# A change to a kernel

A Trainium2 kernel in raw Bass. Each change is traced through the code before it is run; then its result is given, and at the end why.

## The inputs

From the reference program:

~~~python
D_MODEL = 1024
BATCH = 1
SEQ = 512
DEPTH = 2
DEC_BATCH = 8
DEC_SEQ = 1
PAST_LEN = 4096
PAGE_SIZE = 128
MLA_HEADS = 8
Q_RANK = 384
KV_RANK = 256
NOPE_DIM = 64
ROPE_DIM = 32
V_DIM = 64
MLA_WIDTH = MLA_HEADS * V_DIM
ROPE_THETA = 10000.0
Q_BLOCK = 128
GMLP_GROUPS = 8
GMLP_CHUNK = 128
GMLP_WIDTH = 512
GMLP_GDIM = GMLP_WIDTH // GMLP_GROUPS
GLA_HEADS = 4
GLA_DK = 64
GLA_DV = 128
GLA_KW = GLA_HEADS * GLA_DK
GLA_VW = GLA_HEADS * GLA_DV
GLA_GATE_RANK = 16
GLA_TAU = 16.0
GLA_CHUNK = 64
N_BRANCH = 3
D_FF = ((8 * D_MODEL // 3 + 255) // 256) * 256
IN_SPLITS = (Q_RANK, KV_RANK, ROPE_DIM, GMLP_WIDTH, GMLP_WIDTH, GLA_KW, GLA_KW, GLA_VW,
             GLA_GATE_RANK, GLA_VW, N_BRANCH * D_MODEL)
D_IN = sum(IN_SPLITS)
kernel_name = 'hybrid_mla_gmlp_gla_decoder_step'
~~~

The reference program's inputs, by name, type and shape:

~~~text
x_prompt: float32 [1, 512, 1024]
x_sample: float32 [8, 1, 1024]
cache_ckv: float32 [2, 320, 128, 256]
cache_krope: float32 [2, 320, 128, 32]
state_gla: float32 [2, 8, 4, 64, 128]
page_table: int32 [8, 32]
g_mix: float32 [2, 1024]
w_in: float32 [2, 1024, 6320]
g_q: float32 [2, 384]
w_uq: float32 [2, 384, 8, 96]
g_kv: float32 [2, 256]
w_uk: float32 [2, 256, 8, 64]
w_uv: float32 [2, 256, 8, 64]
g_v: float32 [2, 512]
b_v: float32 [2, 512]
w_s: float32 [2, 8, 128, 128]
b_s: float32 [2, 8, 128]
w_a2: float32 [2, 16, 256]
b_a: float32 [2, 256]
g_gla: float32 [2, 128]
w_pa: float32 [2, 512, 1024]
w_pb: float32 [2, 512, 1024]
w_pc: float32 [2, 512, 1024]
w_o: float32 [2, 1024, 1024]
g_ffn: float32 [2, 1024]
w_gu: float32 [2, 1024, 5632]
w_down: float32 [2, 2816, 1024]
g_final: float32 [1024]
~~~

## The kernel

This version passes the check below. Parts that the changes do not touch are left out, as marked.

~~~python
import numpy as np
from contextlib import ExitStack
import concourse.bass as bass
from concourse import mybir
F32, F32R, BF16, I32 = mybir.dt.float32, mybir.dt.float32r, mybir.dt.bfloat16, mybir.dt.int32
ALU, ACT, AX = mybir.AluOpType, mybir.ActivationFunctionType, mybir.AxisListType
D, TP, TS, DEPTH, DEC = 1024, 512, 8, 2, 8
T, HT = TP + TS, (TP + TS) // 2
KD = D // 128
PAGE, NPG = 128, 32
H, QR, KVR, NOPE, ROPE = 8, 384, 256, 64, 32
GW, GH, GV = 512, 4, 128
DFF = 2816
KF = DFF // 128
C_Q, C_KV, C_KR, C_U, C_V = 0, 384, 640, 672, 1184
C_GQ, C_GK, C_GV, C_GA, C_GG, C_GATE = 1696, 1952, 2208, 2720, 2736, 3248
SC = float((NOPE + ROPE) ** -0.5)
NEG = -1e30
LEVELS = [16, 8, 4, 2, 1, 32, 64]
POFF = {3: 0, 0: 512, 2: 640, 1: 1024}
TOFF = {0: 0, 1: 512, 3: 896, 2: 1024}
G_MIX, G_Q, G_KV, G_V, B_V, B_A, G_GLA, G_FFN, G_FIN = 0, 8, 11, 13, 17, 21, 23, 24, 32
# ... lines 23 to 39 stand in the diff
    inv = np.power(np.float32(10000.0), -np.arange(16, dtype=np.float32) * np.float32(2.0) / np.float32(32.0)).astype(np.float32)
    ang = (pos[None, :] * inv[:, None]).astype(np.float32)
    cos, sin = np.cos(ang), np.sin(ang)
    cos2, sin2 = np.concatenate([cos, cos]), np.concatenate([-sin, sin])
    one = np.ones((64, T), np.float32)
    rot = np.concatenate([one, cos2, sin2, cos2, sin2, one, cos2, cos2, cos2, cos2, sin2, sin2, sin2, sin2])
    rot = rot.reshape(4, 128, T).transpose(1, 0, 2).reshape(128, 4 * T)
    i = np.arange(128)
    ident = np.eye(128)
# ... lines 49 to 77 left out
def host_slab(name, v, l):
# ... lines 79 to 103 left out
    if name == "ga":
# ... lines 105 to 126 left out
def laid_out(v):
# ... lines 128 to 140 left out
    uk = v["w_uk"].reshape(DEPTH, KVR, 4, 128).transpose(0, 2, 3, 1)
# ... lines 142 to 161 left out
    def mark(self, key, event=None, by=1):
        sem = self.sem(key)
        self.count[key] += by
        self.last = (key, self.count[key])
        if event is not None:
            layer = -1 if event.split()[0] in ("raw", "whi", "wlo") else self.layer
            assert (layer, event) not in self.at, event
            self.at[layer, event] = self.last
        return sem, by
    def same(self, event, other):
        self.at[self.layer, event] = self.at[self.layer, other]
    def upto(self, event, layer=None):
        if not self.known:
            return self.sem("pages_loaded"), 16
        layer = self.layer if layer is None else layer
        key, value = self.known[layer, event] if (layer, event) in self.known else self.known[-1, event]
        return self.sem(key), value
# ... lines 179 to 181 left out
def plan():
    groups, slabs, narrow = [], [], set()
    def lin(*names):
        for n in names:
            groups.append(n)
            slabs.append((n, n))
    lin("ckv0")
    groups.append("n1")
    lin("ckv1", "krA")
    groups.append("nkv")
    lin("krB", "cq0", "cq1", "cq2")
    groups.extend(["nq", "v01", "v23", "smpT"])
# ... lines 194 to 197 left out
    def scores(h):
        groups.extend([f"s{h}a", f"s{h}b"])
    lin("v0", "q0", "q1")
    key(0)
    lin("v1")
    scores(0)
    lin("q2", "v2")
    for h in range(8):
# ... lines 206 to 210 left out
        if h in PROMPT_FILLERS:
            lin(PROMPT_FILLERS[h])
        else:
            groups.extend({4: ["bm"], 5: ["ql"], 7: ["bv", "Sn"]}[h])
# ... lines 215 to 217 left out
        if h + 3 < 8:
            lin(f"q{h + 3}")
    groups.extend(["K0", "o7"])
    wide = len(groups)
    for n, name in enumerate(KEY_FILLERS):
        lin(name)
        groups.extend(f"K{w // 4}" for w in range(KEY_START[n], KEY_START[n + 1]) if w % 4 == 0)
        if n == 2:
            groups.extend(["vt01", "vt23"])
        if n == 4:
            groups.extend([f"mx{i}" for i in range(4)])
    groups.extend(["at", "as"])
    lin("g10")
    groups.extend(["pn", "pt0n", "O"])
    for c in range(8):
        if c < 7:
            groups.append(f"pt{c + 1}n")
# ... lines 235 to 240 stand in the diff
    lin("g01")
    between = (["oh", "Ks0"], ["P00", "Us0"], ["Ks1", "g02", "os0"], ["P01", "Us1"], ["g03", "os1"], ["P02"], ["g04"])
    for n, names in enumerate(between):
        groups.extend([f"L{2 * n}", f"L{2 * n + 1}"])
        for name in names:
            (lin if name[0] in "gP" else groups.append)(name)
    groups.extend(["Kt0", "Kt1"])
    lin("P03")
    groups.extend(["U0", "U1"])
    lin("g05")
    groups.append("oc0")
    lin("P04")
    groups.extend(["no00", "no01", "oc1"])
    lin("g06")
    groups.extend(["no10", "no11"])
    lin("P05", "g07", "P06", "P07", "g20", "g21")
    for m in range(8):
        lin(f"P2{m}")
        if m < 6:
            lin(f"g2{m + 2}")
    lin(*[f"wo{m}" for m in range(8)])
    for f in range(KF):
        lin(f"gt{f}")
        if f == 0:
            groups.append("n2")
        lin(f"up{f}")
    for m in range(8):
        groups.append(f"dn{m}")
        slabs.extend((f"dn{m}{i}", f"dn{m}") for i in range(3))
# ... lines 270 to 281 left out
def places(groups, narrow):
    at, before, held, turn = {}, {}, {}, 0
    first, used = {}, [-3, -3, -2, -2, -4, -4, -1, -1]
    for n, g in enumerate(groups):
# ... lines 286 to 289 left out
        elif g in ("pn", "O"):
# ... lines 291 to 295 left out
        elif g in ("mx1", "mx3"):
# ... lines 297 to 310 left out
        before[g] = sorted({held[b] for b in banks if b in held}, key=groups.index)
# ... lines 312 to 328 left out
def trunk(nc, a, known):
    groups, slabs, narrow = plan()
    first_bank, before, ahead = places(groups, narrow)
    si = {n: i for i, (n, _) in enumerate(slabs)}
    NS = len(slabs)
    stack = ExitStack()
    with stack:
        S = Signals(nc, stack, known)
        mark, upto, own = S.mark, S.upto, S.own
        cursor = [(nc.sbuf_base + 31) // 32 * 32]
        top = [0]
        def sb(name, shape, dt=F32):
            size = int(np.prod(shape[1:])) * mybir.dt.size(dt)
            t = nc.alloc_sbuf_tensor_at(name, shape, dt, offset=cursor[0])
            cursor[0] += (size + 31) // 32 * 32
            top[0] = max(top[0], cursor[0])
            return t
        x_at = cursor[0]
        xT = sb("xT", [128, KD, T])
        hh, hl = sb("hh", [128, KD, T], F32R), sb("hl", [128, KD, T], F32R)
        raw_at = cursor[0]
        raw = [sb(f"raw{i}", [128, 1024]) for i in range(RAW_RING)]
        cursor[0] = raw_at
# ... lines 352 to 357 left out
        var, rs0, rs = sb("var", [128, T]), sb("rs0", [128, T]), sb("rs", [128, T])
# ... lines 359 to 369 left out
        cursor[0] = x_at
        brh[1], brl[1] = sb("hbh", [128, 4, T], F32R), sb("hbl", [128, 4, T], F32R)
        cursor[0] = x_at
        brh[0], brl[0] = sb("hah", [128, 4, T], F32R), sb("hal", [128, 4, T], F32R)
        cursor[0] = fixed
        oa = sb("oa", [128, 4, TP])
        kx_most = sb("kx_most", [128, 7, KCOL])
        mix_at = fixed + 16640
        cursor[0] = mix_at
        macc = sb("macc", [128, KD, T])
        after_acc = cursor[0]
        cursor[0] = mix_at
# ... lines 382 to 388 left out
        cursor[0] = after_acc
# ... lines 390 to 415 left out
        cursor[0] = mix_at
        wukT = sb("wukT", [128, 4, 2, 128])
        cursor[0] = mix_at + 4160
        kx_last = sb("kx_last", [128, 1, KCOL])
        cursor[0] = mix_at + 6240
        vtok = sb("vtok", [128, 4, 512])
        assert cursor[0] <= after_acc
        cursor[0] = tail_at
        wsT = sb("wsT", [128, 8, 128])
        bsb, w00 = sb("bsb", [128, 4, 128]), sb("w00", [128, 4])
        cursor[0] = tail_at
# ... lines 427 to 429 left out
        cursor[0] = sample_at
        wuvf = sb("wuvf", [128, 2, 512])
        Oacc, OT = sb("Oacc", [128, KVR]), sb("OT", [128, 2, 128])
        assert cursor[0] <= queries_at
        cursor[0] = queries_at
        qlz = sb("qlz", [128, 6, DEC, 32])
        ring_at = cursor[0]
        kpg = [sb(f"kpg{i}", [128, 4, 2, KCOL]) for i in range(K_SLOTS)]
        after_ring = cursor[0]
        assert ring_at + 4 * 8 * KCOL <= after_queries and cursor[0] <= after_heads
        cursor[0] = ring_at
        vpg = [sb(f"vpg{i}", [128, 4, KVR]) for i in range(V_SLOTS)]
        pT = [sb("pT0", [128, 4, 128])]
        pTn = sb("pTn", [8, 128])
        assert cursor[0] <= after_ring
        cursor[0] = queries_at
# ... lines 446 to 451 stand in the diff
        pT.append(sb("pT1", [128, 4, 128]))
        ysm = sb("ysm", [128, 4, TS])
        sgs = [sb(f"sg{i}", [128, 2, T]) for i in range(2)]
        ga = sb("ga", [17, T])
        efs, ebl = sb("efs", [128, 2, TS]), sb("ebl", [128, 2, 4])
        mxs, lc = sb("mxs", [128, 9]), sb("lc", [128, 9])
        nms, rec = sb("nms", [128, 2]), sb("rec", [128, 4])
        wa2 = sb("wa2", [17, 256])
        zsm = sb("zsm", [128, 2, 2 * TS])
        assert cursor[0] <= tail_at, (cursor[0], tail_at)
        cursor[0] = fixed
# ... lines 463 to 465 left out
        assert cursor[0] <= mix_at
        cursor[0] = after_acc
        brh[2], brl[2] = sb("hch", [128, 4, T], F32R), sb("hcl", [128, 4, T], F32R)
        after_c = cursor[0]
        cursor[0] = sq_at
        ztok, stok = sb("ztok", [128, 4, 256]), sb("stok", [128, 4, 256])
        assert cursor[0] <= var_at
        cursor[0] = sq_at
        kvs = sb("kvs", [8, 3, 128])
        cursor[0] = var_at
        bts = [sb(f"bt{p}", [128, TP]) for p in range(2)]
        assert cursor[0] <= var_at + 4160
        cursor[0] = queries_at
        S0, S1 = sb("S0", [128, DEC, 128]), sb("S1", [128, DEC, 128])
        assert cursor[0] <= after_c
        cursor[0] = after_c
# ... lines 482 to 489 left out
        cursor[0] = after_ring
# ... lines 491 to 496 left out
        cursor[0] = ring_at + 4 * 1024 * V_SLOTS
        assert after_c + 5 * 4096 <= cursor[0]
        Salls = [sb("Sall0", [128, 5, 128])]
        cursor[0] = after_ring
        Salls.append(sb("Sall1", [128, 5, 128]))
        cursor[0] = mix_at
        mh = sb("mh", [128, KD, T], F32R)
        cursor[0] = after_c
        ml = sb("ml", [128, KD, T], F32R)
        cursor[0] = fixed
# ... lines 507 to 512 left out
        def pair(g, n=HT):
            s = first_bank[g]
            return PS[:, s:s + 2, 0:n]
        def halves(ap):
            return ap.rearrange("p (a b) -> p a b", a=2)
# ... lines 518 to 524 left out
        def wait_slab_used(eng, who, i):
# ... lines 526 to 528 left out
            eng.wait_ge(*upto(f"pe {last}" if is_last else f"read {name}", l))
# ... lines 530 to 554 left out
        def _(dve):
# ... lines 556 to 558 left out
            def weights(i):
                while split[0] <= min(max(S.layer, 0) * NS + i + AHEAD, DEPTH * NS - 1):
                    k = split[0]
                    n = slab_columns(slabs[k % NS][0])
                    s = k % RAW_RING
                    dve.wait_ge(*upto(f"whi {k}"))
                    dve.tensor_tensor(wl[s][:, 0:n], raw[s][:, 0:n], wh[k % W_RING][:, 0:n].bitcast(F32), ALU.subtract).then_inc(*mark("w_low_ready", f"wlo {k}"))
                    split[0] += 1
# ... lines 567 to 572 left out
            def rsqrt(c, width, eps, out):
                dve.wait_ge(*upto(f"pe {c}"))
                dve.wait_ge(*own())
                dve.tensor_scalar(halves(var[:, :]), pair(c), 1.0 / width, eps, ALU.mult, ALU.add).then_inc(*mark("var_ready", f"free {c}"))
# ... lines 577 to 603 left out
            def evac(g, dst, src, e=None):
                dve.wait_ge(*upto(f"pe {g}"))
                dve.tensor_copy(dst, src).then_inc(*mark("dve_evac", e or f"free {g}"))
# ... lines 607 to 619 left out
            for k in range(8):
                dve.wait_ge(*upto(f"x in {k}"))
                y = scaled_row(xT, k, G_MIX, "h", -1)
                if prev is not None:
                    lo(f"h{k - 1}", [(hl[:, k - 1, :], prev[:, :], hh[:, k - 1, :])])
# ... lines 625 to 627 left out
            lo("h7", [(hl[:, 7, :], prev[:, :], hh[:, 7, :])])
# ... lines 629 to 634 left out
            for l in range(DEPTH):
                S.enter(l)
                def low_rank(n, dst):
                    weights(si[n])
                    dve.wait_ge(*upto(f"pe {n}"))
                    dve.tensor_tensor(halves(dst), pair(n), halves(rs[:, :]), ALU.mult).then_inc(*mark("dve_evac", f"free {n}"))
                weights(si["ckv0"])
                rsqrt("n1", D, 1e-6, rs)
# ... lines 643 to 647 left out
                dve.tensor_tensor(halves(krt[:, :]), pair("krA"), halves(rotk[:, 0, :]), ALU.mult).then_inc(*mark("dve_evac", "free krA"))
                rsqrt("nkv", KVR, 1e-6, var)
# ... lines 650 to 652 left out
                dve.tensor_tensor(halves(krot[:, :]), pair("krB"), halves(rotk[:, 1, :]), ALU.mult).then_inc(*mark("dve_evac", "free krB"))
# ... lines 654 to 658 left out
                dve.tensor_tensor(krot[:, :], krot[:, :], rs[:, :], ALU.mult).then_inc(*mark("value_ready", "krot"))
# ... lines 660 to 665 left out
                for i, g in enumerate(("v01", "v23")):
                    lo(g, [(vl[:, 2 * i:2 * i + 2, :], pair(g, 512), vh[:, 2 * i:2 * i + 2, :])])
# ... lines 668 to 671 left out
                dve.tensor_copy(smp[0:8, 256:288], bank("smpT")[0:8, 256 + 64:256 + 96]).then_inc(*mark("dve_evac", "free smpT"))
                dve.tensor_copy(kn[:, 0:2, :], ckvf[:, :, TP:T])
                dve.tensor_copy(kn[:, 2, :], krot[:, TP:T]).then_inc(*mark("dve_evac", "kn"))
                normed(3, lambda k: cqf[:, k, :], G_Q, cqh, cql, "cqn")
                def queries(h):
# ... lines 677 to 680 left out
                    dve.tensor_tensor(halves(y[:, :]), pair(f"q{h}"), halves(rot[:, e, :]), ALU.mult).then_inc(*mark("value_ready", f"y q{h}"))
                    dve.wait_ge(*upto(f"y q{h}"))
                    dve.wait_ge(*own())
                    dve.tensor_copy(qsf[:, h, :], y[:, TP:T]).then_inc(*mark("dve_evac", f"qs {h}"))
# ... lines 685 to 713 left out
                def turned(h, half):
                    if half == "a":
                        lo(f"pt{h}a", [(PTl[:, 0:1024].rearrange("p (a b) -> p a b", a=2), pair(f"pt{h}a", 512),
# ... lines 717 to 719 left out
                def centred():
                    dve.wait_ge(*upto("pe bm"))
                    dve.wait_ge(*upto("v summed"))
                    for i in range(4):
                        ins = dve.scalar_tensor_tensor(halves(vf[:, i, :]), pair("bm"), -1.0 / GW, halves(vf[:, i, :]),
                                                       ALU.mult, ALU.add)
                        ins.then_inc(*mark("value_ready", f"vc {i}" if i < 3 else "free bm"))
                def latent_queries():
# ... lines 728 to 738 left out
                    ins.then_inc(*mark("dve_evac", "free ql"))
# ... lines 740 to 748 left out
                for h in range(8):
# ... lines 750 to 763 left out
                    elif h == 7:
                        dve.wait_ge(*upto("pe Sn"))
                        dve.tensor_tensor(sn8[:, :], bank("Sn")[:, 0:8], newm[:, 0:8], ALU.add).then_inc(*mark("dve_evac", "free Sn"))
# ... lines 767 to 779 left out
                def key_maximum(n):
                    dve.wait_ge(*upto(f"free K{n}"))
                    dve.tensor_reduce(mxs[:, n:n + 1], scs[:, 512 * n:512 * n + 512], AX.X, ALU.max).then_inc(*mark("dve_evac", f"max K{n}"))
                def spatial():
                    dve.wait_ge(*upto("u scaled"))
                    pend = []
                    for i in range(4):
# ... lines 787 to 791 left out
                        dve.tensor_tensor(y[:, 0:TP].rearrange("p (c t) -> p c t", c=4),
                                          bank(f"mx{i}").rearrange("p (c t) -> p c t", c=4),
                                          bsb[:, i, :].unsqueeze(1).broadcast_to([128, 4, 128]), ALU.add).then_inc(*mark("dve_evac", f"free mx{i}"))
# ... lines 795 to 801 left out
                for n, name in enumerate(KEY_FILLERS):
# ... lines 803 to 807 left out
                    if name == "ga":
                        dve.memset(ga[:, :], 1.0).then_inc(*mark("dve_step"))
                        dve.wait_ge(*own())
                        dve.wait_ge(*upto("pe ga"))
                        dve.tensor_tensor(halves(ga[0:16, :]), pair("ga")[0:16], halves(rs[0:16, :]), ALU.mult).then_inc(*mark("dve_evac", "free ga"))
                    elif name[:2] == "gq":
                        dve.wait_ge(*upto("ha kept"))
                        dve.wait_ge(*upto(f"pe {name}"))
                        dve.scalar_tensor_tensor(halves(gqs[int(name[2])][:, :]), pair(name), 0.125, halves(rs[:, :]), ALU.mult, ALU.mult).then_inc(*mark("dve_evac", f"free {name}"))
                    else:
                        p, e = int(name[2]), int(name[-1])
                        if name == "gv00":
                            dve.wait_ge(*upto("read K11"))
                        dst = {"gk": gks[p][:, :], "gv": gvs[p][:, e, :], "gg": sgs[p][:, e, :]}[name[:2]]
                        dve.wait_ge(*upto(f"pe {name}"))
                        dve.tensor_tensor(halves(dst), pair(name), halves(rs[:, :]), ALU.mult).then_inc(*mark("dve_evac", f"free {name}"))
                    if n == 3:
                        dve.wait_ge(*upto("act uf"))
                        for i in range(4):
                            ins = dve.tensor_tensor(uf[:, i, :], uf[:, i, :], rs[:, :], ALU.mult)
                        ins.then_inc(*mark("dve_step", "u scaled"))
                    if n == 2:
                        dve.wait_ge(*upto("out ckv"))
                        dve.wait_ge(*upto("out kr"))
                        for k, g in enumerate(("vt01", "vt23")):
                            evac(g, vtok[:, 2 * k:2 * k + 2, :], pair(g, 512))
# ... lines 834 to 839 left out
                def gate(j, m):
# ... lines 841 to 844 left out
                    dve.tensor_tensor(halves(gsig[m % 2][:, :]), pair(f"g{j}{m}"), halves(rs[:, :]), ALU.mult).then_inc(*mark("gate_scaled", f"gate {j}{m}"))
                def merged(j, m):
                    dve.wait_ge(*upto(f"sig {j}{m}"))
                    dve.wait_ge(*upto(f"pe P{j}{m}"))
                    if j == 1:
                        dve.tensor_tensor(halves(macc[:, m, :]), pair(f"P1{m}"), halves(gsig[m % 2][:, :]), ALU.mult).then_inc(*mark("dve_evac", f"free P1{m}"))
                        return
                    dve.wait_ge(*own())
                    dve.tensor_tensor(halves(gtmp[:, :]), pair(f"P{j}{m}"), halves(gsig[m % 2][:, :]), ALU.mult).then_inc(*mark("dve_evac", f"free P{j}{m}"))
# ... lines 854 to 857 left out
                dve.tensor_scalar(ztok[:, :, :].rearrange("p (a c) d -> p a (c d)", a=2), pair("at", 512), 0.0, None, ALU.min).then_inc(*mark("value_ready", "zmin"))
# ... lines 859 to 892 left out
                for c in range(8):
                    if c:
                        gate(1, c)
                    if c < 7:
                        if c:
                            dve.wait_ge(*upto(f"read V{8 * c - 1}"))
# ... lines 899 to 910 left out
                        for i in range(3):
                            difference(i)
                    if c == 6:
                        dve.wait_ge(*upto("pe pt6n"))
                        for i in range(2):
                            decayed(i)
                            difference(i + 3)
                    if c == 7:
                        for i in (2, 3):
# ... lines 920 to 925 stand in the diff
                dve.tensor_reduce(rec[:, 0:1], lc[:, :], AX.X, ALU.add).then_inc(*mark("dve_step"))
                dve.wait_ge(*own())
                dve.reciprocal(rec[:, 1:2], rec[:, 0:1]).then_inc(*mark("dve_step"))
                dve.wait_ge(*own())
                dve.tensor_scalar(rec[:, 2:4], newm[:, 8:10], rec[:, 1:2], None, ALU.mult).then_inc(*mark("dve_step"))
                dve.wait_ge(*own())
                dve.wait_ge(*upto("pe O"))
                dve.tensor_scalar(Oacc[:, :], bank("O")[:, 0:256], rec[:, 2:3], None, ALU.mult).then_inc(*mark("dve_step"))
                dve.wait_ge(*own())
                dve.scalar_tensor_tensor(Oacc[:, :], bank("O")[:, 256:512], rec[:, 3:4], Oacc[:, :], ALU.mult, ALU.add).then_inc(*mark("dve_evac", "free O"))
                def sample_output():
# ... lines 937 to 941 left out
                    ins.then_inc(*mark("dve_evac", "free oh"))
                    lo("ysm", [(brl[0][:, :, TP:T], ysm[:, :, :], brh[0][:, :, TP:T])])
                def sample_state(p):
# ... lines 945 to 953 left out
                    ins.then_inc(*mark("dve_evac", f"free Us{p}"))
# ... lines 955 to 960 left out
                def near(i):
# ... lines 962 to 964 left out
                    dve.copy_predicated(ATd[p][:, :, :, :], lev[:, n, :].bitcast(I32).unsqueeze(1).unsqueeze(1).broadcast_to([128, 2, 4, 32]),
                                        pair(f"L{i}", 128).rearrange("p a (c t) -> p a c t", c=4)).then_inc(*mark("dve_evac", f"free L{i}"))
# ... lines 967 to 970 left out
                for p in range(2):
                    dve.wait_ge(*upto(f"pe D{p}"))
                    dve.tensor_tensor(ATd[p][:, :, :, :], pair(f"D{p}", 128).rearrange("p a (c t) -> p a c t", c=4),
                                      lev[:, 5, :].unsqueeze(1).unsqueeze(1).broadcast_to([128, 2, 4, 32]), ALU.mult).then_inc(*mark("dve_evac", f"free D{p}"))
# ... lines 975 to 1013 left out
                for p in range(2):
# ... lines 1015 to 1024 left out
                    ins.then_inc(*mark("dve_evac", f"free U{p}"))
                def head_variances(p):
                    for e in range(2):
                        dve.wait_ge(*upto(f"pe no{p}{e}"))
                        dve.tensor_scalar(halves(hv[e][:, :]), pair(f"no{p}{e}"), 1.0 / GV, 1e-6, ALU.mult, ALU.add).then_inc(*mark("var_ready", f"free no{p}{e}"))
# ... lines 1030 to 1039 left out
                def head_output(p, e):
# ... lines 1041 to 1047 left out
                    dve.tensor_tensor(y[:, :], y[:, :], sgs[p][:, e, :], ALU.mult).then_inc(*mark("value_ready", f"y hc{p}{e}"))
# ... lines 1049 to 1091 left out
                def gather(c, m):
                    if 2 <= m < 8:
                        dve.wait_ge(*upto(f"square {c}{m - 1}"))
                        dve.wait_ge(*own())
                        dve.tensor_tensor(rs[:, :], rs[:, :], sq[(m - 1) % 2][:, :], ALU.add).then_inc(*mark("squares_added", f"added {c}{m - 1}"))
                prev = None
                for m in range(8):
# ... lines 1099 to 1101 left out
                    dve.tensor_tensor(halves(xT[:, m, :]), pair(f"wo{m}"), halves(xT[:, m, :]), ALU.add).then_inc(*mark("dve_evac", f"free wo{m}"))
                    y = scaled_row(xT, m, G_FFN, "f", l)
                    if prev is not None:
                        lo(f"f{m - 1}", [(hl[:, m - 1, :], prev[:, :], hh[:, m - 1, :])])
                    prev = y
                lo("f7", [(hl[:, 7, :], prev[:, :], hh[:, 7, :])])
                prev = None
                for f in range(KF):
                    weights(si[f"gt{f}"])
                    if f == 0:
                        rsqrt("n2", D, 1e-6, rs)
# ... lines 1113 to 1116 left out
                    dve.tensor_tensor(halves(fsig[f % 2][:, :]), pair(f"gt{f}"), halves(rs[:, :]), ALU.mult).then_inc(*mark("gate_scaled", f"scaled {f}"))
# ... lines 1118 to 1121 left out
                    dve.tensor_tensor(fsig[f % 2][:, :], fsig[f % 2][:, :], rs[:, :], ALU.mult).then_inc(*mark("dve_step"))
                    dve.wait_ge(*own())
                    dve.wait_ge(*upto(f"pe up{f}"))
                    dve.tensor_tensor(halves(y[:, :]), pair(f"up{f}"), halves(fsig[f % 2][:, :]), ALU.mult).then_inc(*mark("value_ready", f"y ff{f}"))
# ... lines 1126 to 1128 left out
                for m in range(8):
# ... lines 1130 to 1133 left out
                    dve.tensor_tensor(halves(xT[:, m, :]), pair(f"dn{m}"), halves(xT[:, m, :]), ALU.add).then_inc(*mark("dve_evac", f"free dn{m}"))
                    if l + 1 < DEPTH:
# ... lines 1136 to 1138 left out
                        if prev is not None:
                            lo(f"h{m - 1}", [(hl[:, m - 1, :], prev[:, :], hh[:, m - 1, :])])
                        prev = y
                if prev is not None:
                    lo("h7", [(hl[:, 7, :], prev[:, :], hh[:, 7, :])])
            dve.wait_ge(*upto("pe nx"))
            dve.wait_ge(*own())
            dve.tensor_scalar(halves(var[:, :]), PS[:, 6:8, 0:HT], 1.0 / D, 1e-6, ALU.mult, ALU.add).then_inc(*mark("end_var"))
            dve.wait_ge(S.sem("end_rs0"), 1)
            dve.tensor_tensor(rs[:, :], rs0[:, :], rs0[:, :], ALU.mult).then_inc(S.sem("end_step"), 1)
            dve.wait_ge(S.sem("end_step"), 1)
            dve.scalar_tensor_tensor(rs[:, :], rs[:, :], -0.5, var[:, :], ALU.mult, ALU.mult).then_inc(S.sem("end_step"), 1)
            dve.wait_ge(S.sem("end_step"), 2)
            dve.scalar_tensor_tensor(rs[:, :], rs[:, :], 1.5, rs0[:, :], ALU.add, ALU.mult).then_inc(S.sem("end_step"), 1)
            dve.wait_ge(S.sem("end_step"), 3)
            for k in range(8):
                dve.scalar_tensor_tensor(xT[:, k, :], xT[:, k, :], gn[:, G_FIN + k:G_FIN + k + 1], rs[:, :],
                                         ALU.mult, ALU.mult).then_inc(S.sem("end_y"), 1)
        @block.scalar
        def _(act):
# ... lines 1159 to 1165 left out
            def weights(i):
                while split[0] <= min(max(S.layer, 0) * NS + i + AHEAD, DEPTH * NS - 1):
                    k = split[0]
                    act.wait_ge(*upto(f"raw {k}"))
                    if k >= W_RING:
                        wait_slab_used(act, "act", k - W_RING)
                    n = slab_columns(slabs[k % NS][0])
                    act.activation(wh[k % W_RING][:, 0:n], raw[k % RAW_RING][:, 0:n], ACT.Copy).then_inc(*mark("w_high_ready", f"whi {k}"))
                    split[0] += 1
                    load(k + RAW_RING - W_RING)
            nsq = [0]
            def square(src, halved=False):
# ... lines 1178 to 1180 left out
                act.activation(halves(sq[i % 2][:, :]) if halved else sq[i % 2][:, :], src, ACT.Square).then_inc(*mark("square_ready", f"sq {i}"))
# ... lines 1182 to 1201 left out
            for k in range(8):
# ... lines 1203 to 1207 left out
                hi(f"h{k}", [(hh[:, k, :], y[:, :])], [f"y h{k}"])
# ... lines 1209 to 1211 left out
            for l in range(DEPTH):
# ... lines 1213 to 1233 left out
                for i, g in enumerate(("v01", "v23")):
                    hi(g, [(vh[:, 2 * i:2 * i + 2, :], pair(g, 512))], [f"pe {g}"])
# ... lines 1236 to 1256 left out
                def turned(h, half):
                    if half == "a":
                        hi(f"pt{h}a", [(PTh[:, 0:1024].rearrange("p (a b) -> p a b", a=2), pair(f"pt{h}a", 512))],
# ... lines 1260 to 1266 left out
                def branch_b(name):
# ... lines 1268 to 1270 left out
                    act.activation(halves(dst), pair(name), ACT.Copy).then_inc(*mark("act_evac", f"free {name}"))
# ... lines 1272 to 1311 left out
                def branch_c(name):
                    if name[:2] == "gg":
                        act.wait_ge(*upto(f"free {name}"))
                        dst = sgs[int(name[2])][:, int(name[3]), :]
                        act.activation(dst, dst, ACT.Silu).then_inc(*mark("act_step", f"silu {name}"))
                for n, name in enumerate(KEY_FILLERS):
# ... lines 1318 to 1325 left out
                    branch_c(name)
# ... lines 1327 to 1334 left out
                act.activation(stok[:, :, :].rearrange("p (a c) d -> p a (c d)", a=2), pair("at", 512), ACT.Abs).then_inc(*mark("act_evac", "free at"))
# ... lines 1336 to 1346 left out
                        act.activation(dds[i % 3][:, :], dds[i % 3][:, :], ACT.Exp).then_inc(*mark("act_evac", f"E {i}"))
                    else:
                        act.wait_ge(*upto(f"z {i - 3}"))
                        act.activation(dds[i % 3][:, :], bts[p][:, :], ACT.Exp).then_inc(*mark("act_evac", f"E {i}"))
                for c in range(8):
                    weights(si[f"P1{c}"])
                    if c == 2:
                        act.wait_ge(*upto("pe bb"))
# ... lines 1355 to 1360 stand in the diff
                        for i in range(3):
                            decays(i)
                    if c == 6:
                        for i in (3, 4):
                            decays(i)
                    if c == 7:
                        act.activation(efs[:, :, :], zsm[:, 0, :].rearrange("p (a b) -> p a b", a=2), ACT.Exp, scale=1.0 / 16.0)
                        for p in range(2):
# ... lines 1369 to 1371 left out
                def far(i):
# ... lines 1373 to 1375 left out
                    src = pair(f"L{i}", 512).rearrange("p a (c t) -> p a c t", c=4)
# ... lines 1377 to 1419 left out
                for p in range(2):
                    act.wait_ge(*upto(f"pe Vt{p}"))
                    act.activation(Vts[p][:, :, :, :].rearrange("p (a c) v w -> p a (c v w)", a=2), pair(f"Vt{p}", 512), ACT.Copy).then_inc(*mark("act_evac", f"free Vt{p}"))
# ... lines 1423 to 1480 left out
                def row_square(c, m):
# ... lines 1482 to 1485 left out
                    act.activation(sq[m % 2][:, :] if m else rs[:, :], xT[:, m, :], ACT.Square).then_inc(*mark("square_ready", f"square {c}{m}"))
                for m in range(9):
                    if m < 8:
                        weights(si[f"wo{m}"])
                    if m:
# ... lines 1491 to 1493 left out
                        hi(f"f{m - 1}", [(hh[:, m - 1, :], y[:, :])], [f"y f{m - 1}"])
# ... lines 1495 to 1508 left out
                for m in range(9):
# ... lines 1510 to 1512 left out
                    if m:
                        act.wait_ge(*upto(f"free dn{m - 1}"))
                        row_square("nx", m - 1)
                        if l + 1 < DEPTH:
                            y = ynext()
                            hi(f"h{m - 1}", [(hh[:, m - 1, :], y[:, :])], [f"y h{m - 1}"])
# ... lines 1519 to 1521 left out
        def _(pe):
# ... lines 1523 to 1537 left out
            def linear(g, parts, xh, xl, c0=0, full=T, ready=None):
                begin(g)
                total = sum(nk_of(n) for n in parts)
                k0 = 0
                for n in parts:
                    pe.wait_ge(*upto(f"wlo {S.layer * NS + si[n]}"))
                    for k in range(nk_of(n)):
                        if ready:
                            pe.wait_ge(*upto(f"{ready}{k0}", S.layer - (ready == "lo h")))
                        w = [slab(n, True)[:, k, c0:c0 + 128], slab(n, False)[:, k, c0:c0 + 128]]
                        if full == T:
                            for b in range(2):
                                c = slice(HT * b, HT * b + HT)
                                ins = passes(bank(g, b)[:, 0:HT], w, [xh[:, k0, c], xl[:, k0, c]], k0, k0 == 0, k0 == total - 1)
                        else:
                            ins = passes(bank(g)[:, 0:full], w, [xh[:, k0, 0:full], xl[:, k0, 0:full]], k0, k0 == 0, k0 == total - 1)
                        k0 += 1
                    if n != parts[-1]:
                        ins.then_inc(*mark("slab_read", f"read {n}"))
                ins.then_inc(*mark("group_ready", f"pe {g}"))
# ... lines 1558 to 1576 left out
            def row_sum(c, place, of, layer):
                for tile, e, stop in ((rs, f"added {of}6", False), (sq[1], f"square {of}7", True)):
# ... lines 1579 to 1588 left out
            for l in range(DEPTH):
# ... lines 1590 to 1592 left out
                linear("ckv0", ["ckv0"], hh, hl, ready="lo h")
# ... lines 1594 to 1598 left out
                linear("ckv1", ["ckv1"], hh, hl)
                linear("krA", ["krA"], hh, hl)
# ... lines 1601 to 1603 left out
                linear("krB", ["krB"], hh, hl)
                linear("cq0", ["cq0"], hh, hl)
                linear("cq1", ["cq1"], hh, hl)
                linear("cq2", ["cq2"], hh, hl)
# ... lines 1608 to 1628 left out
                def query(h):
                    linear(f"q{h}", [f"q{h}"], cqh, cql, ready=None if h else "lo cqn")
                def key(j):
                    linear(f"k{j}", [f"uk{j}"], ckvh, ckvl, 0, TP)
# ... lines 1633 to 1699 left out
                def branch_b(name):
                    linear(name, [name], hh, hl)
# ... lines 1702 to 1736 left out
                def keys(w):
# ... lines 1738 to 1753 left out
                    if w % 4 < 3:
                        ins.then_inc(*mark("keys_read", f"read K{w}"))
                    else:
                        ins.then_inc(*mark("group_ready", f"pe K{n}"))
                        S.same(f"read K{w}", f"pe K{n}")
# ... lines 1759 to 1764 left out
                def values(col):
                    c = col // 4
                    pe.wait_ge(*upto(f"free pt{c}n"))
                    for g in range(2):
                        u = 2 * col + g
                        pe.wait_ge(*upto(f"values {u}"))
                        for bj in range(4):
                            r = slice(32 * bj, 32 * bj + 32)
                            ins = pe.matmul(bank("O")[r, 256 * g:256 * g + 256], pT[c % 2][:, col % 4, r],
                                            vpg[VALUE_SLOT[u]][:, bj, :], start=False, stop=u == 63)
                        if u < 63:
                            ins.then_inc(*mark("values_read", f"read V{u}"))
                    if col == 31:
                        ins.then_inc(*mark("group_ready", "pe O"))
# ... lines 1779 to 1803 left out
                for n, name in enumerate(KEY_FILLERS):
                    begin(name)
                    pe.wait_ge(*upto(f"wlo {l * NS + si[name]}"))
                    for k in range(8):
                        for b in range(2):
                            c = slice(HT * b, HT * b + HT)
                            ins = passes(bank(name, b)[:, 0:HT], [slab(name, True)[:, k, :], slab(name, False)[:, k, :]],
                                         [hh[:, k, c], hl[:, k, c]], k, k == 0, k == 7)
                        if k == 7:
                            ins.then_inc(*mark("group_ready", f"pe {name}"))
                        if k in KEY_STEPS[n]:
                            keys(KEY_START[n] + KEY_STEPS[n].index(k))
# ... lines 1816 to 1820 left out
                pe.wait_ge(*upto("free ga"))
                pe.wait_ge(*upto("ld wa2"))
                for c in range(4):
                    ins = pe.matmul(bank("at", c // 2)[:, 256 * (c % 2):256 * (c % 2) + 256], ga[:, 128 * c:128 * c + 128], wa2[:, :], start=True, stop=True)
                ins.then_inc(*mark("group_ready", "pe at"))
                begin("as")
                for p in range(2):
                    ins = pe.matmul(bank("as")[:, 8 * p:8 * p + 8], wa2[:, 128 * p:128 * p + 128], ga[:, TP:T], start=True, stop=True)
# ... lines 1829 to 1831 left out
                for k in range(8):
# ... lines 1833 to 1837 left out
                    for b in range(2):
                        c = slice(HT * b, HT * b + HT)
                        ins = passes(bank("g10", b)[:, 0:HT], [slab("g10", True)[:, k, :], slab("g10", False)[:, k, :]],
                                     [hh[:, k, c], hl[:, k, c]], k, k == 0, k == 7)
                ins.then_inc(*mark("group_ready", "pe g10"))
                begin("O")
                pe.wait_ge(*upto("free pn"))
                for bj in range(4):
                    r = slice(32 * bj, 32 * bj + 32)
                    pe.matmul(bank("O")[r, :].rearrange("p (g r) -> p g r", g=2), pTn[:, r],
                              smp[:, 0:256].unsqueeze(1).broadcast_to([8, 2, 256]), start=True, stop=False)
                for c in range(8):
# ... lines 1850 to 1852 left out
                    values(4 * c + 1)
                    if c == 2:
                        begin("bb")
                        pe.wait_ge(*upto("lf"))
                        for p in range(2):
                            for n in range(4):
                                ins = pe.matmul(bank("bb", p)[:, 128 * n:128 * n + 128], ztok[:, n, 128 * p:128 * p + 128], tri[:, :], start=True, stop=True)
                        ins.then_inc(*mark("group_ready", "pe bb"))
# ... lines 1861 to 1866 stand in the diff
                    else:
                        linear("g00", ["g00"], hh, hl)
                        values(4 * c + 3)
                def gate(j, m):
                    linear(f"g{j}{m}", [f"g{j}{m}"], hh, hl)
                def branch(j, m):
                    pe.wait_ge(*upto("lo ysm" if j == 0 else "lo hc11"))
                    linear(f"P{j}{m}", [f"P{j}{m}"], brh[j], brl[j])
# ... lines 1875 to 1950 left out
                pe.wait_ge(*upto("free O"))
# ... lines 1952 to 2013 left out
                for m in range(8):
                    linear(f"wo{m}", [f"wo{m}"], mh, ml, ready=None if m else "lo mix")
                for f in range(KF):
                    linear(f"gt{f}", [f"gt{f}"], hh, hl, ready=None if f else "lo f")
# ... lines 2018 to 2020 left out
                    linear(f"up{f}", [f"up{f}"], hh, hl)
                for m in range(8):
                    linear(f"dn{m}", [f"dn{m}{i}" for i in range(3)], fh, fl, ready=None if m else "lo ff")
# ... lines 2024 to 2027 left out
        def _(sp):
# ... lines 2029 to 2041 left out
            for l in range(DEPTH):
# ... lines 2043 to 2074 left out
                for i in range(16):
# ... lines 2076 to 2085 left out
                    if KEY_HOLDER[w] is not None:
                        sp.wait_ge(*upto(f"read K{KEY_HOLDER[w]}"))
# ... lines 2088 to 2095 left out
                for i in range(16):
                    numbers = page_numbers(mybir.EngineType.SP, 2 * i)
                    for q in range(2):
                        u = 4 * i + 2 * q
                        sp.wait_ge(*upto(SLOT_LEFT[VALUE_SLOT[u]] if VALUE_HOLDER[u] is None else f"read V{VALUE_HOLDER[u]}"))
                        for bj in range(4):
                            sp.dma_start(vpg[VALUE_SLOT[u]][:, bj, :],
                                         a["cache_vals"][bass.ds(l, 1), bass.ds(numbers[4 * q + bj], 1), :, :].rearrange("a n p r -> p (a n r)")).then_inc(
                                *mark(f"values_loaded{VALUE_SLOT[u]}", f"values {u}" if bj == 3 else None, 16))
# ... lines 2105 to 2111 stand in the diff
                    sp.dma_start(a["new_gla_sample"][bass.ds(l, 1), :, 2 * p:2 * p + 2, :, :].rearrange("a b h k v -> (a h k) b v"), S1[:, :, :]).then_inc(*mark("gla_s_stored", f"out S1 {p}", 16))
                    if p == 0:
                        sp.dma_start(S0[:, :, :], a["state_gla"][bass.ds(l, 1), :, 2:4, :, :].rearrange("a b h k v -> (a h k) b v")).then_inc(*mark("s0_loaded", "S0 1", 16))
                for p in range(2):
                    sp.wait_ge(*upto(f"free U{p}"))
                    sp.dma_start(a["new_gla_prompt"][bass.ds(l, 1), 0, 2 * p:2 * p + 2, :, :].rearrange("a h k v -> (a h k) v"), Salls[p][:, 4, :]).then_inc(*mark("gla_stored", f"out Sall {p}", 16))
                sp.wait_ge(*upto("pe P07"))
                sp.dma_start(xT[:, :, :], a["x_keep"]).then_inc(*mark("x_back", "x back", 16))
# ... lines 2120 to 2128 left out
        def _(pool):
            S.enter(-1)
            pool.wait_ge(*upto("pages clamped"))
            for l in range(DEPTH):
# ... lines 2133 to 2136 left out
                for k in range(4):
                    pool.wait_ge(*upto(f"free v{k}"))
                    pool.tensor_tensor(vf[:, k, :], vf[:, k, :], rs[:, :], ALU.mult).then_inc(*mark("pool_step"))
# ... lines 2140 to 2148 left out
                for w in [3, 1] + list(range(5, 32, 2)):
# ... lines 2150 to 2152 left out
                    if KEY_HOLDER[w] is not None:
                        pool.wait_ge(*upto(f"read K{KEY_HOLDER[w]}"))
# ... lines 2155 to 2159 left out
                for i in range(16):
                    numbers = page_numbers(mybir.EngineType.Pool, 2 * i + 1)
                    for q in range(2):
                        u = 4 * i + 2 * q + 1
                        pool.wait_ge(*upto(SLOT_LEFT[VALUE_SLOT[u]] if VALUE_HOLDER[u] is None else f"read V{VALUE_HOLDER[u]}"))
                        for bj in range(4):
                            pool.dma_start(vpg[VALUE_SLOT[u]][:, bj, :],
                                           a["cache_vals"][bass.ds(l, 1), bass.ds(numbers[4 * q + bj], 1), :, :].rearrange("a n p r -> p (a n r)")).then_inc(
                                *mark(f"values_too_loaded{VALUE_SLOT[u]}", f"values {u}" if bj == 3 else None, 16))
# ... lines 2169 to 2177 left out
_OUTS = [("y_t", (128, KD, T)), ("new_ckv_prompt", (DEPTH, 128, 2, TP)), ("new_krope_prompt", (DEPTH, ROPE, TP)),
         ("new_gla_prompt", (DEPTH, 1, GH, 64, GV)), ("new_ckv_sample", (DEPTH, DEC, 1, KVR)),
         ("new_krope_sample", (DEPTH, DEC, 1, ROPE)), ("new_gla_sample", (DEPTH, DEC, GH, 64, GV)),
         ("new_gmlp_v_sample", (DEPTH, 128, 4, DEC))]
def kernel(**inputs):
# ... lines 2183 to 2204 left out
    ckv = o["new_ckv_prompt"].transpose(0, 3, 2, 1).reshape(DEPTH, 1, TP, KVR)
# ... lines 2206 to 2209 left out
~~~

## The check

Each version is built for the chip and then run in the instruction-level simulator with its race detector on. The run must end, and the outputs must be finite and agree with the reference within bounds. A version can fail by a data race, a semaphore race, a deadlock, NaN or inf, wrong values, a read of memory that it has not written, or a refusal by the build. The simulator fills memory that was never written with NaN and refuses most reads of bytes that still belong to an earlier tile. The race detector takes semaphore waits and drains, with what follows from them, as order. Queue order serves between TensorE's matmuls and transposes, except in the row-tile case below; on another engine it does not order a compute instruction's write after an earlier compute instruction's read, whatever the distance. It also counts as data races, when nothing orders them, two engines on one PSUM bank and 32-partition quadrant, reads included; two matmuls from different row tiles of one tiling mode into one bank and quadrant; and two Pool instructions in which different Q7 cores both read or both write the same 16 partitions, the cores being counted from each operand's start partition. A wait on an engine's compute instruction covers its earlier compute instructions. Most reads of SBUF or PSUM bytes last written under another tensor's name are refused, padding included.

## Change 1, to the kernel above

~~~diff
--- before.py
+++ after.py
@@ -23,17 +23,17 @@
 RAW_RING, W_RING, AHEAD = 5, 3, 2
 K_SLOTS, V_SLOTS = 3, 6
 KCOL = 2 * PAGE + PAGE * ROPE // 128
-KEY_FILLERS = ("ga", "gg00", "gg01", "gq0", "gk0", "gv00", "gv01", "gq1", "gk1", "gv10", "gv11", "gg10", "gg11")
+KEY_FILLERS = ("ga", "gg00", "gg01", "gq0", "gk0", "gv00", "gv01", "gq1", "gk1", "gv10", "gv11", "gg10")
 KEYS_FIRST = 2
-KEY_STEPS = [(2, 5, 7) if n % 3 == 1 else (3, 7) for n in range(len(KEY_FILLERS))]
+KEY_STEPS = [(2, 5, 7) if n % 2 == 1 else (3, 7) for n in range(len(KEY_FILLERS))]
 KEY_START = [KEYS_FIRST + sum(len(s) for s in KEY_STEPS[:n]) for n in range(len(KEY_FILLERS) + 1)]
 KEYS_DONE = {next(n for n in range(len(KEY_FILLERS)) if KEY_START[n + 1] >= 4 * k + 4): k for k in range(8)}
 KEY_SLOT = [w % 4 if w < 12 else (w - 12) % K_SLOTS for w in range(32)]
 KEY_HOLDER = [max((v for v in range(w) if KEY_SLOT[v] == KEY_SLOT[w]), default=None) for w in range(32)]
 FIRST_SLOTS, LATER_SLOTS = (7, 8, 5, 0, 1, 2, 3, 4, 6), (5, 0, 1, 2, 3, 4, 6)
-VALUE_SLOT = [FIRST_SLOTS[u % 9] if u < 27 else LATER_SLOTS[(u - 27) % 7] for u in range(64)]
+VALUE_SLOT = [9, 10] + [FIRST_SLOTS[(u - 2) % 9] if u < 29 else LATER_SLOTS[(u - 29) % 7] for u in range(2, 64)]
 VALUE_HOLDER = [max((v for v in range(u) if VALUE_SLOT[v] == VALUE_SLOT[u]), default=None) for u in range(64)]
-SLOT_LEFT = {7: "pe mx3", 8: "pe mx3", 5: "read K29", 0: "read K30", 1: "read K30", 2: "read K31", 3: "read K31", 4: "read K31", 6: "read K31"}
+SLOT_LEFT = {9: "pe mx3", 10: "pe mx3", 7: "pe mx3", 8: "pe mx3", 5: "read K29", 0: "read K30", 1: "read K30", 2: "read K31", 3: "read K31", 4: "read K31", 6: "read K31"}
 PROMPT_FILLERS = {0: "v3", 1: "u0", 2: "u1", 3: "u2", 6: "u3"}
 def constants():
     pos = np.concatenate([np.arange(TP), np.full(TS, NPG * PAGE)]).astype(np.float32)
@@ -235,6 +235,8 @@
         if c == 2:
             groups.append("bb")
         lin(f"P1{c}")
+        if c == 3:
+            lin("gg11")
         lin(f"g1{c + 1}" if c < 7 else "g00")
     narrow.update(groups[wide:])
     groups.extend(["Vt0", "Vt1", "D0", "D1", "Ot"])
@@ -446,6 +448,8 @@
         vpg.append(sb("vpg6", [128, 4, KVR]))
         cursor[0] = mix_at + 4 * 2080
         vpg.extend(sb(f"vpg{i}", [128, 4, KVR]) for i in (7, 8))
+        cursor[0] = mix_at
+        vpg.extend(sb(f"vpg{i}", [128, 4, KVR]) for i in (9, 10))
         assert cursor[0] <= after_acc
         cursor[0] = after_ring
         scs = sb("scs", [128, NPG * PAGE])
@@ -920,6 +924,10 @@
                             decayed(i)
                             difference(i + 3)
                     merged(1, c)
+                    if c == 3:
+                        weights(si["gg11"])
+                        dve.wait_ge(*upto("pe gg11"))
+                        dve.tensor_tensor(halves(sgs[1][:, 1, :]), pair("gg11"), halves(rs[:, :]), ALU.mult).then_inc(*mark("dve_evac", "free gg11"))
                     weights(si[f"g1{c + 1}" if c < 7 else "g00"])
                 gate(0, 0)
                 dve.wait_ge(*upto("exps 7"))
@@ -1355,6 +1363,9 @@
                         for p in range(2):
                             ins = act.activation(bts[p][:, :], bank("bb", p), ACT.Copy, scale=1.0 / 16.0)
                         ins.then_inc(*mark("act_evac", "free bb"))
+                    if c == 3:
+                        weights(si["gg11"])
+                        branch_c("gg11")
                     if c < 7:
                         gate(1, c + 1)
                     if c == 5:
@@ -1861,6 +1872,8 @@
                     pe.wait_ge(*upto("lo hb3"))
                     linear(f"P1{c}", [f"P1{c}"], brh[1], brl[1])
                     values(4 * c + 2)
+                    if c == 3:
+                        linear("gg11", ["gg11"], hh, hl)
                     if c < 7:
                         values(4 * c + 3)
                         linear(f"g1{c + 1}", [f"g1{c + 1}"], hh, hl)
@@ -2105,7 +2118,7 @@
                 sp.dma_start(wuvf[:, :, :], a["w_uv"][bass.ds(l, 1), :, :].rearrange("a (k p) m -> p (a k) m", p=128)).then_inc(*mark("wuvf_loaded", "ld wuvf", 16))
                 sp.wait_ge(*upto("pe P17"))
                 sp.dma_start(brl[0][:, :, 0:TP].bitcast(F32), a["ha_keep"]).then_inc(*mark("ha_back", "ha back", 16))
-                sp.wait_ge(*upto("read V61"))
+                sp.wait_ge(*upto("pe O"))
                 sp.dma_start(S0[:, :, :], a["state_gla"][bass.ds(l, 1), :, 0:2, :, :].rearrange("a b h k v -> (a h k) b v")).then_inc(*mark("s0_loaded", "S0 0", 16))
                 for p in range(2):
                     sp.wait_ge(*upto(f"free Us{p}"))
~~~

### Trace

1. Hunks in order.
- Constants: `gg11` leaves `KEY_FILLERS` (13 to 12 entries). `KEY_STEPS` has three steps where `n % 2 == 1`. `VALUE_SLOT` puts u=0,1 in new slots 9 and 10 and shifts the rest by two. `SLOT_LEFT` gains 9 and 10, both `"pe mx3"`.
- `plan()`: `lin("gg11")` comes after `P13`, before `g14`.
- Allocation: `vpg9`, `vpg10` at `mix_at`, 4096 bytes each.
- DVE, c==3: `weights`, wait `pe gg11`, evacuate to `sgs[1][:,1,:]`, mark `free gg11`.
- ACT, c==3: `weights`, then `branch_c("gg11")` (Silu in place).
- PE, c==3: `linear("gg11", ...)` after `values(14)`.
- SP: the `S0` load waits for `pe O` instead of `read V61`.

2. Do the key counts still reach 32? Steps: 6×3 + 6×2 = 30, plus `KEYS_FIRST` 2. `KEY_START` = 2,4,7,9,12,14,17,19,22,24,27,29,32. `KEYS_DONE` gives n = 0,2,3,5,7,8,10,11 for k = 0..7, all distinct, so no entry overwrites another. The plan opens K1 at n=1, K2 at n=2, K3 at n=4, K4 at n=5, K5 at n=7, K6 at n=9 and K7 at n=10. These match the fillers in which w=4,8,...,28 fall.

3. Could a buffer written in a filler now come too early against key reads? The old starts were 2,4,7,9,11,14,16,18,21,23,25,28; the new ones are equal or later at every n. Reads finished before each `pe {name}` are also equal or more: n=4 has w up to 12 in both, and n=10 has 27 against 26. `gv00` (n=5) waits for `read K11`, read in n=3. K4 now begins in the filler where K3 ends (w=15, then 16). n=2 shows the same shape with w=7 and 8 in the printed passing version. The draining order in the omitted filler lines is not visible, but completion of K3 precedes K4's begin on PE, so ACT can drain K3 without needing anything after it.

4. Value slots by hand. u=0→9, 1→10, 2→7, 3→8, 4→5, 5→0, 6→1, 7→2, 8→3, 9→4, 10→6, 11→7. The middle: 20→7, 21→8, 28→6, 29→5, 30→0. The end: 57→5, 58→0, 59→1, 60→2, 61→3, 62→4, 63→6. Holders are computed by `max`, so u=29 waits for `read V22` (slot 5: 4, 13, 22). Could any holder be u=63, which never gets a `read V63` mark? It is the last u, so it is nobody's holder. Semaphores are keyed by engine and slot; a reload waits until the previous content was read, and that read waited for its full count. `values_loaded9` and `values_too_loaded10` are each used once a layer.

5. New bytes, 0..8192 of `mix_at`. Named tenants there: `wukT` 0..4096, `kx_last` 4160..5312 (KCOL = 288), `vtok` 6240..14432, `macc` rows 0..3 (2080 each), and `mh`. Lines 382 to 388 put more at `mix_at`; they are not printed.
Is the load of u=0,1 after the earlier tenants' last reads? Both wait for `pe mx3`. `kx_last` belongs to the fourth key slot, used for w = 3, 7, 11 only, and w=11 is now read in n=3, while the mx groups follow n=4. `vtok` is written by DVE after `out ckv` and `out kr` and feeds the mx products. `ql`, which takes `wukT`, comes at head 5. The PSUM page of the Trainium skill says that matmuls start and complete in program order, so `pe mx3` covers those PE reads. `mh` and `macc` of the earlier layer end before the `wo` matmuls, again earlier on PE.

6. Does `macc` overwrite values before they are read? Row 0 is written in `merged(1, 0)` after `pe P10`; row 1, which also touches the first bytes of `vpg10`, after `pe P11`. Slots 9 and 10 are read only by u=0,1, column 0. PE runs `values(1)` before `P10`, and column 0 precedes column 1 (its call is in the omitted start of the body). So `pe P10` covers both reads. For slots 7 and 8 the last users are u=20,21, column 10, c=2; rows 4 and up are written from c=4 after `P14`. Closed by `dve.wait_ge(*upto(f"pe P{j}{m}"))`.

7. Space: `vpg10` ends at 8192, under `macc`'s 16640, so the assert holds; `vpg8` ended at 16512 before the cursor was reset. List positions run 0..5, 6, 7, 8, 9, 10, agreeing with slot numbers.

8. `gg11` on three queues. Slab order is P13, gg11, g14. PE issues P13, `values(14)`, gg11, `values(15)`, g14, in plan order. DVE handles gate 13, the pt4n copy, merged P13, gg11, gate 14, the same order, so whatever bank `places` gives, the free it needs comes from work DVE reaches first.
Weights: DVE's `weights(si["g13"])` at the end of c=2 splits up to gg11, and needs `whi` for it. ACT must split that in its `gate(1, 3)`, whose body is omitted; the same lookahead (g13 + 2) was needed with g14 in that position, and would have hung otherwise. At c=3 ACT's `weights(si["gg11"])` reaches P14, needing P13 used; P13 needs only earlier splits. DVE's matching call then finds `whi` of P14.

9. Can ACT block on `free gg11` while DVE needs ACT? Before that evacuation DVE needs `sig 13`, made in ACT's c=2 `gate(1, 3)`, and `pe P13`. PE's `values(14)` needs u=28 (slot 6, holder 19) and 29 (holder 22), both read already. The printed ACT loop between `weights(si[f"P1{c}"])` and `gate` holds no score exponentials, so pt4n depends on nothing later there. No cycle is found.

10. Operands: DVE reads one PSUM tensor and `rs` from SBUF, which is legal. `bts` occupies `var_at` to +4096, ending before `rs` at +4160, so `rs` survives; the gates read it later still. `sgs[1]` keeps its address, and Silu waits for `free gg11`, so `head_output` reads a value made earlier than its own time. What orders it after Silu is in omitted lines; by the naming, event `silu gg11` is still marked once per layer.

11. `S0` overlays `vpg6` at `queries_at`. Slot 6's last user moved from u=61 to u=63, whose completion is `pe O`, marked at column 31. The wait moved with it. `S1`, at +4096..8192, touches `vpg0`, which starts at +6144 and is last used at u=58; DVE waits for `pe O` before `sample_state`. Does waiting for `pe O` stall SP into a cycle? g00 and `values(31)` need only loads that SP issued earlier and the Pool queue's own. Slots 3 and 4 are now held until 61 and 62; the waits of later tenants there partly lie in omitted lines, and the printed DVE path passes `pe O` first.

12. Weighing: the counts close, the two new slots are single-use, and the one wait tied to the old slot rotation was moved. The riskiest access is the DMA into `vpg10` over `kx_last` and `vtok`, closed by `10: "pe mx3"`, with reuse by `macc` closed by the wait on `pe P10`. What remains is an unseen tenant or a hidden wait named for the old rotation. The forecast is a pass.

Verdict before the run: it passes the check (chance of passing: 86 in 100).

### Result

The version passed the check. It also gave the right result on a Trainium2 chip.

## Why change 1 passed

A near version failed with a data race:

~~~text
RaceCondition: Single-core race (core 0)
WRITE(S0_182) without proper synchronization with prior op WRITE(vpg6_150) that updates values_too_loaded6 to 208, but this WRITE only waited on values_too_loaded6 >= 192. Both are SDMA packets (numbered per (queue, engine) ring, over the whole run, in the order their producers registered them): prior is packets on SWDGE queue 0 (qPoolDynamic) engines 0,1,2,3,4,5,6,7,8,9,10,11,12,13,14,15 (#252 on engine 0); current is packets on HWDGE queue of SP (qSPDynamicHW) engines 0,1,2,3,4,5,6,7,8,9,10,11,12,13,14,15 (#289 on engine 0): different DMA queues, and nothing but a waited semaphore orders pac [cut]
[cut]
~~~

From that version to this one:

~~~diff
--- before.py
+++ after.py
@@ -2119,5 +2119,5 @@
                 sp.wait_ge(*upto("pe P17"))
                 sp.dma_start(brl[0][:, :, 0:TP].bitcast(F32), a["ha_keep"]).then_inc(*mark("ha_back", "ha back", 16))
-                sp.wait_ge(*upto("read V61"))
+                sp.wait_ge(*upto("pe O"))
                 sp.dma_start(S0[:, :, :], a["state_gla"][bass.ds(l, 1), :, 0:2, :, :].rearrange("a b h k v -> (a h k) b v")).then_inc(*mark("s0_loaded", "S0 0", 16))
                 for p in range(2):
~~~

The change shifts the value ring by two. With `(u - 29) % 7`, slot 6 now goes to u=35, 42, 49, 56 and 63; before, `(u - 27) % 7` ended it at u=61. `S0` and `vpg6` both start at `queries_at`, so the load of `S0` may start only after u=63 is loaded and read. `sp.wait_ge(*upto("pe O"))` keeps this. In `values`, u=63 has no `read V` mark; its last matmul carries `pe O`, after PE waited for `values 63`.

The near version kept `read V61`, now a read of slot 3. Odd units are loaded by Pool; for slot 6 these are 19, 35, 49 and 63, each four DMAs of 16. Reads up to u=61 imply 3 × 64 = 192 on `values_too_loaded6`; the first DMA of u=63 raises it to 208. The message shows exactly these: waited for 192, prior op at 208, `WRITE(S0_182)` against `WRITE(vpg6_150)`. Only the `S0` wait differs between the versions.

The deciding rule stands in the message (only a waited semaphore orders the two queues) and in the DMA page of the Trainium skill: two DMAs are not ordered, even on one engine. That the near version would give wrong values on a chip, in `S0` or in the values of u=63 that PE has still to read, is inferred, not run.

The trace in hindsight. The forecast was right, and step 11 decided it: slot 6's last user "moved from u=61 to u=63", with the wait moved along. The near version's message confirms this.

Two steps are wrong in a detail. Step 5 says "`mh` and `macc` of the earlier layer end before the `wo` matmuls"; `mh` is the operand of `linear(f"wo{m}", [f"wo{m}"], mh, ml, ...)`, so its last read is in `wo7`, still ahead of the next layer's `pe mx3` on PE. Step 11 says that `g00` and `values(31)` need only loads of SP and Pool, but the slabs, that of `g00` among them, are loaded by a call in ACT's `weights`, `load(k + RAW_RING - W_RING)`; no cycle came of it, since the run ended. Step 12 ranks `vpg10` as riskiest; the near failure was at `vpg6`.

The counts in steps 2, 3, 4 and 8 recount correctly. Steps 3, 5, 6, 8, 10 and 11 rested partly on left-out lines; the pass settles their doubts about unseen tenants, the ring's order and the order after Silu for the simulator.

To carry over. When a change shifts a slot rotation, recompute the last user of each slot, and check every wait that names a unit by number before a later tensor is loaded over that slot's bytes.
